# A change to a kernel

A Trainium2 kernel in raw Bass. Each change is traced through the code before it is run; then its result is given, and at the end why.

## The inputs

From the reference program:

~~~python
D_MODEL = 1024
BATCH = 1
SEQ = 128
DEPTH = 1
DEC_BATCH = 1
DEC_SEQ = 512
PAST_LEN = 256
GRID_W = 64
ATT_WIDTH = D_MODEL // 2
CONV_WIDTH = D_MODEL - ATT_WIDTH
HEAD_DIM = 64
N_ATT_HEADS = ATT_WIDTH // HEAD_DIM
CONV_K = 3
WIN_ROWS_MAX = 8
WIN_COLS = 16
COL_BLOCK = 16
KEY_SPAN = COL_BLOCK + WIN_COLS
N_COL_BLOCKS = GRID_W // COL_BLOCK
CTX_Q_BLOCK = 128
N_GROUPS = 4
EXPERTS_PER_GROUP = 4
N_EXPERTS = N_GROUPS * EXPERTS_PER_GROUP
TOP_K = 2
D_EXPERT = D_MODEL // 4
ALPHA = (2 * DEPTH) ** 0.25
BETA = (8 * DEPTH) ** -0.25
LN_EPS = 1e-5
NEG_INF = -1e30
kernel_name = "hybrid_natten_shortconv_hmoe_diffusion_step"
_drawn_inputs = setup_inputs
def setup_inputs(seed: int = 0) -> dict:
    key = jax.random.key(seed)
    ks = jax.random.split(key, 22)
    D = D_MODEL
    mix = ATT_WIDTH + CONV_WIDTH
    def nrm(k, shape, s):
        return s * jax.random.normal(k, shape, jnp.float32)
    return {
        "x_prompt": nrm(ks[0], (BATCH, SEQ, D), 1.0),
        "x_sample": nrm(ks[1], (DEC_BATCH, DEC_SEQ, D), 1.0),
        "cache_k": nrm(ks[2], (DEC_BATCH, DEPTH, N_ATT_HEADS, PAST_LEN, HEAD_DIM), 1.0),
        "cache_v": nrm(ks[3], (DEC_BATCH, DEPTH, N_ATT_HEADS, PAST_LEN, HEAD_DIM), 1.0),
        "c": nrm(ks[4], (DEC_BATCH, D), 1.0),
        "c_ctx": nrm(ks[5], (D,), 1.0),
        "w_ada": nrm(ks[6], (DEPTH, D, 6 * D), 0.5 * D ** -0.5),
        "b_ada": nrm(ks[7], (DEPTH, 6 * D), 0.02),
        "w_in": nrm(ks[8], (DEPTH, D, 3 * ATT_WIDTH + 3 * CONV_WIDTH), D ** -0.5),
        "conv_w": nrm(ks[9], (DEPTH, CONV_K, CONV_WIDTH), CONV_K ** -0.5),
        "rpb": nrm(ks[10], (DEPTH, N_ATT_HEADS, 2 * WIN_ROWS_MAX - 1, 2 * WIN_COLS - 1), 0.1),
        "w_out": nrm(ks[11], (DEPTH, mix, D), BETA * mix ** -0.5),
        "ln1_g": 1.0 + nrm(ks[12], (DEPTH, D), 0.02),
        "ln1_b": nrm(ks[13], (DEPTH, D), 0.02),
        "w_router_group": nrm(ks[14], (DEPTH, D, N_GROUPS), D ** -0.5),
        "b_router_group": nrm(ks[15], (DEPTH, N_GROUPS), 0.01),
        "w_router_expert": nrm(ks[16], (DEPTH, D, N_EXPERTS), D ** -0.5),
        "b_router_expert": nrm(ks[17], (DEPTH, N_EXPERTS), 0.01),
        "w_expert_in": nrm(ks[18], (DEPTH, N_EXPERTS, D, 2 * D_EXPERT), D ** -0.5),
        "w_expert_out": nrm(ks[19], (DEPTH, N_EXPERTS, D_EXPERT, D), BETA * D_EXPERT ** -0.5),
        "ln2_g": 1.0 + nrm(ks[20], (DEPTH, D), 0.02),
        "ln2_b": nrm(ks[21], (DEPTH, D), 0.02),
    }
def setup_inputs(seed=0):
    import zlib
    import numpy as np
    out = dict(_drawn_inputs(seed))
    spreads = {}
    factors = {'cache_k': 8.0,
     'cache_v': 6.845,
     'rpb': 64.0,
     'ln1_g': 2.789,
     'b_router_group': 159.06,
     'b_router_expert': 45.259,
     'ln2_g': 25.804,
     'ln2_b': 23.994,
     'ln1_b': 3.844}
    for name, (base, spread) in spreads.items():
        noise = np.random.default_rng([zlib.crc32(name.encode()), seed]).standard_normal(out[name].shape)
        drawn = base * np.exp(spread * noise) if base else spread * noise
        out[name] = __import__('jax').numpy.asarray(drawn.astype(out[name].dtype))
    for name, factor in factors.items():
        out[name] = (out[name] * factor).astype(out[name].dtype)
    return out
~~~

## The kernel

This version passes the check below. Parts that the changes do not touch are left out, as marked.

~~~python
import concourse.bass as bass
from concourse import mybir
from contextlib import ExitStack
def build(nc, ins, outs):
    fp32 = mybir.dt.float32
    fp32r = mybir.dt.float32r
    i32 = mybir.dt.int32
    ALU = mybir.AluOpType
    ACT = mybir.ActivationFunctionType
    AX = mybir.AxisListType
    NS = ins["x_sample"].shape[1]
    NP = ins["x_prompt"].shape[1]
    D = ins["x_sample"].shape[2]
    TOK = NS + NP
    P = 128
    KD = D // P
    NT = TOK // P
    TS = NS // P
    HEADS, PAST, DH = ins["cache_k"].shape[2:]
    AW = HEADS * DH
    HP = HEADS // 2
    GRID = 64
    ROWS = NS // GRID
    NB, CB, SPAN = 4, 16, 32
    KEY0 = [0, 8, 24, 32]
    KIND = [2, 1, 1, 0]
    LOC = ROWS * SPAN
    NE = ins["w_expert_in"].shape[1]
    NG = 4
    EG = NE // NG
    DE = ins["w_expert_out"].shape[2]
    CH = 512
    HALF = TOK // 2
    ALPHA = 2.0 ** 0.25
    EPS = 1e-5
    CAP = P
    MORE = (2 * TOK) // CAP
    SLOTS = (NE + MORE) * CAP
    NA = 2 * 6
    RP0 = CB
# ... lines 41 to 48 stand in the diff
    C_OVER = C_E128 + NE
    C_TOK = C_OVER + NE
    C_IOTA = C_TOK + NT
    C_BACK = C_IOTA + MORE
    C_CH = C_BACK + P
# ... lines 54 to 56 left out
    with ctx:
        def sb(name, shape, dt=fp32):
            return ctx.enter_context(nc.sbuf_tensor(name, shape, dt))
        def sem(name):
            return ctx.enter_context(nc.semaphore(name))
        act_hi = sb("act_hi", [P, KD * TOK], fp32r)
        act_lo = sb("act_lo", [P, KD * TOK], fp32r)
        w_hi = sb("w_hi", [P, 2, KD * CH], fp32r)
# ... lines 65 to 71 stand in the diff
        cols = sb("cols", [P, P])
# ... lines 73 to 79 stand in the diff
        over_col = sb("over_col", [P, 1], i32)
        slot_i = sb("slot_i", [P, 2, NT], i32)
        PS = ctx.enter_context(nc.psum_tensor("PS", [P, 8, 512], fp32))
        ones = rows
        ident = const[:, C_ID:C_ID + P]
        back = const[:, C_BACK:C_BACK + P]
        tri = const[:, C_TRI:C_TRI + P]
        mask3 = const[:, C_MASK:C_MASK + 3 * SPAN].rearrange("p (a k) -> p a k", a=3)
        def dram(name, shape, dt=fp32):
            return nc.dram_tensor(name, shape, dt, kind="Internal").ap()
        def dap(t, offset, pattern):
            return bass.AP(tensor=t.tensor, offset=offset, ap=pattern)
        v_dram = dram("v_scratch", (NS, AW))
        rp_dram = dram("rpb_padded", (HEADS * DR, RPW))
        bias_dram = dram("bias_windows", (HEADS * CB, 3 * TW))
# ... lines 95 to 98 left out
        qT = g1[:, 0:HP * TOK].rearrange("p (m t) -> p m t", m=HP)
        kT = g1[:, HP * TOK:2 * HP * TOK].rearrange("p (m t) -> p m t", m=HP)
# ... lines 101 to 105 left out
        conv_o = uni[:, 4 * PADW:8 * PADW].rearrange("p (m t) -> p m t", m=4)
        o = 8 * PADW
        bias_t = uni[:, o:o + 3 * TW].rearrange("p (a r k) -> p a r k", a=3, r=DR)
        h_tmp = uni[:, 6700:6700 + 2 * TOK].rearrange("p (b t) -> p b t", b=2)
        rp_pad = uni[:, 8000:8000 + RPW]
        ck_nat = uni[:, 8064:8064 + 2 * AW].rearrange("p (a n) -> p a n", a=2)
        silu_t = uni[:, 9100:9100 + P]
        mod_row = uni[0:4, 9300:9300 + 2 * CH].rearrange("p (b n) -> p b n", b=2)
        stage = uni[:, 5200:5200 + 2 * AW].rearrange("p (b n) -> p b n", b=2)
        vblk = raw[:, 0, :].rearrange("p (j n) -> p j n", j=8)
# ... lines 116 to 123 stand in the diff
        ln1_g = uni[:, 3 * D:4 * D]
        ln1_b = uni[:, 4 * D:5 * D]
        h2_rows = uni[:, 5200:5200 + 2 * D].rearrange("p (b d) -> p b d", b=2)
        ln_t = uni[:, 8 * D:10 * D].rearrange("p (b d) -> p b d", b=2)
        h2_T = uni[:, 10 * D:11 * D].rearrange("p (k t) -> p k t", k=KD)
        rt = uni[:, 9700:11264]
        slot_hot = uni[:, 8192:8192 + 2 * NT * P].rearrange("p (i s) -> p i s", i=2 * NT)
        chunk_ge = uni[:, 7248:7248 + 2 * NT * (NE + MORE + 1)].rearrange("p (i c) -> p i c", i=2 * NT)
        chunk_tok = uni[:, 7520:7520 + 2 * NT * (NE + MORE)].rearrange("p (i c) -> p i c", i=2 * NT)
        raw_o = uni[:, 0:2 * 2 * D].rearrange("p (b n) -> p b n", b=2)
        hg = uni[:, 4096:4096 + 2 * D].rearrange("p (b n) -> p b n", b=2)
        y_sb = uni[:, 6144:6144 + 2 * D].rearrange("p (b n) -> p b n", b=2)
        sil = uni[:, 8192:8192 + 3 * DE].rearrange("p (b n) -> p b n", b=3)
        list_s = uni[:, 9480:9480 + NE + MORE].bitcast(i32)
        slot_f = uni[:, 9510:9510 + 2 * NT].rearrange("p (c t) -> p c t", c=2)
        hgT_hi = act_hi[:, 0:2 * D].rearrange("p (b k t) -> p b k t", b=2, k=KD)
        hgT_lo = act_lo[:, 0:2 * D].rearrange("p (b k t) -> p b k t", b=2, k=KD)
        aT_hi = act_hi[:, 2 * D:2 * D + 4 * P].rearrange("p (b k t) -> p b k t", b=2, k=2)
        aT_lo = act_lo[:, 2 * D:2 * D + 4 * P].rearrange("p (b k t) -> p b k t", b=2, k=2)
        wo_hi = act_hi[:, 2560:2560 + 2 * D].rearrange("p (k n) -> p k n", k=2)
# ... lines 144 to 152 stand in the diff
        std = small[:, 62:64]
        nbias = small[:, 64:66]
        eps = small[:, 66:67]
        w_ada, w_in, w_out = ins["w_ada"][0], ins["w_in"][0], ins["w_out"][0]
        we_in, we_out = ins["w_expert_in"][0], ins["w_expert_out"][0]
# ... lines 158 to 160 left out
        OUT_N = [18, 19]
        NCH = NA + len(IN_N) + len(OUT_N)
# ... lines 163 to 176 left out
        s_raw = [[sem(f"raw_{b}_half_{h}_loaded") for h in range(2)] for b in range(2)]
# ... lines 178 to 180 left out
        s_ar = sem("mod_sums_copied")
        s_at0 = sem("mod_sums_transposed")
# ... lines 183 to 199 left out
        s_kps = sem("k_prompt_staged")
        s_ck = sem("ctx_k_loaded")
        s_ckt = sem("ctx_k_transposed")
        s_cks = sem("ctx_k_ready")
        s_rpz = sem("rpb_pad_zeroed")
        s_rp = sem("rpb_steps")
# ... lines 206 to 212 stand in the diff
        s_chi = sem("conv_hi_ready")
# ... lines 214 to 220 stand in the diff
        s_pt = sem("probs_transposed")
        s_pts = sem("probs_T_ready")
        s_o = sem("att_out_ready")
        s_pn = sem("probs_normed")
        s_mhi = sem("mix_hi_ready")
        s_mlo = sem("mix_lo_ready")
# ... lines 227 to 310 left out
        def _(sp):
# ... lines 312 to 323 left out
            def mod_vector(dst, v, j):
                sp.dma_start(dst.rearrange("p (s c) -> p s c", s=KD),
                             dap(mod_dram, (v * KD * 2 + j) * P, [[0, P], [2 * P, KD], [1, P]])).then_inc(s_vec[j], 16)
# ... lines 327 to 332 left out
            sp.wait_ge(s_wlo, 2 * (OUT_N[0] + 1))
            for b in range(2):
                sp.wait_ge(s_vout[b], 16 * (TS // 2))
            for n in range(NB):
                for j in range(2):
                    src = dap(v_dram, (j * 4 * GRID + KEY0[n]) * AW, [[GRID * AW, 4], [AW, SPAN], [1, AW]])
                    sp.dma_start(vblk[:, 2 * n + j, :], src).then_inc(s_vb, 16)
            sp.wait_ge(s_wlo, E0)
            sp.wait_ge(s_clo, 4)
# ... lines 342 to 356 stand in the diff
                slot = e % 2
                sp.wait_ge(s_wlo, e + E0 - 1)
                if e == 1:
                    sp.wait_ge(s_h2, NT)
                src = we_in[e].rearrange("(k p) n -> p k n", p=P)
                sp.dma_start(raw_slot(slot)[:, 0:4, :], src[:, 0:4, :]).then_inc(s_raw[slot][0], 16)
                if e >= 2:
                    sp.wait_ge(s_wlp, e - 1)
                sp.dma_start(raw_slot(slot)[:, 4:8, :], src[:, 4:8, :]).then_inc(s_raw[slot][1], 16)
# ... lines 366 to 383 left out
            for j in range(2):
                sp.dma_start(fin_v[:, j, :].rearrange("p (s c) -> p s c", s=KD),
                             dap(mod_dram, (3 * KD * 2 + j) * P, [[0, P], [2 * P, KD], [1, P]])).then_inc(s_fv, 16)
            sp.dma_start(fin_v[:, 2, :], dap(ins["ln2_g"], 0, [[0, P], [1, D]])).then_inc(s_fv, 16)
            sp.dma_start(fin_v[:, 3, :], dap(ins["ln2_b"], 0, [[0, P], [1, D]])).then_inc(s_fv, 16)
# ... lines 389 to 395 left out
        def _(pool):
# ... lines 397 to 403 left out
            pool.dma_start(rp_dram, rp_pad[0:HEADS * DR, :]).then_inc(s_rp, 16)
            pool.wait_ge(s_rp, 32)
            for h in range(HEADS):
                for a in range(3):
                    src = dap(rp_dram, h * DR * RPW + RP0 - CB + 8 * a, [[1, CB], [RPW, DR], [1, SPAN]])
                    pool.dma_start(bias_t[CB * h:CB * h + CB, a, :, :], src).then_inc(s_bt, 16)
            pool.dma_start(ck_nat.rearrange("p a (h d) -> p a h d", h=HEADS)[:, 0],
                           ins["cache_k"][0, 0][:, 0:P, :].rearrange("h t d -> t h d")).then_inc(s_ck, 16)
            pool.dma_start(ck_nat.rearrange("p a (h d) -> p a h d", h=HEADS)[:, 1],
                           ins["cache_k"][0, 0][:, P:2 * P, :].rearrange("h t d -> t h d")).then_inc(s_ck, 16)
            pool.dma_start(wr[:, :, 0:NG], ins["w_router_group"][0].rearrange("(k p) n -> p k n", p=P)).then_inc(s_wrl, 16)
            pool.dma_start(wr[:, :, NG:NG + NE], ins["w_router_expert"][0].rearrange("(k p) n -> p k n", p=P)).then_inc(s_wrl, 16)
            pool.dma_start(rb[:, 0:NG], dap(ins["b_router_group"], 0, [[0, P], [1, NG]])).then_inc(s_rb, 16)
            pool.dma_start(rb[:, NG:NG + NE], dap(ins["b_router_expert"], 0, [[0, P], [1, NE]])).then_inc(s_rb, 16)
            pool.wait_ge(s_rows, 1)
            nc.gpsimd.memset(ones[:, :], 1.0).then_inc(s_rpz, 1)
# ... lines 420 to 439 stand in the diff
                                       g1[:, :]).then_inc(s_yz, 16)
            for n, t in enumerate(T_ORDER):
                pool.wait_ge(s_xn, n + 1)
                nc.gpsimd.tensor_tensor(x1[:, t, :], x1[:, t, :], ln1_g, ALU.mult).then_inc(s_plc, 1)
# ... lines 444 to 446 left out
                nc.gpsimd.tensor_tensor(x1[:, t, :], x1[:, t, :], ln1_b, ALU.add).then_inc(s_x1, 1)
# ... lines 448 to 451 left out
            def gather(c, b, col):
                pool.indirect_dma_start(hg[:, b, :], None, h2_dram,
                                        bass.IndirectOffsetOnAxis(ap=col, axis=0)).then_inc(s_hg[b], 16)
# ... lines 455 to 465 left out
            with pool.If(more > 0):
                with pool.Fori(0, more) as i:
                    pool.wait_ge(s_hgt, i + NE)
                    nc.gpsimd.tensor_copy(over_col[:, :], list_s[:, bass.ds(i + NE, 1)]).then_inc(s_ovc, 1)
                    with pool.If(more > 0):
                        pool.wait_ge(s_ovc, i + 1)
                    pool.indirect_dma_start(hg[:, 1, :], None, h2_dram,
                                            bass.IndirectOffsetOnAxis(ap=over_col[:, 0:1], axis=0)).then_inc(s_ovg, 16)
                    pool.wait_ge(s_ya, i + (NE + 1))
                    pool.dma_start(y_dram[bass.ds((i + NE) * CAP, CAP), :], y_sb[:, 1, :]).then_inc(s_ovs, 16)
# ... lines 476 to 480 left out
            def token_rows(n):
                t = T_ORDER[n]
                for c in range(2):
                    pool.indirect_dma_start(fin_y[:, n, c, :], None, y_dram,
                                            bass.IndirectOffsetOnAxis(ap=slot_i[:, c, t:t + 1], axis=0)).then_inc(s_fy[n], 16)
            def gate_rows(n):
# ... lines 487 to 490 left out
                nc.gpsimd.tensor_tensor(y1, y1, fin_v[:, cond_of(T_ORDER[n]), :], ALU.mult).then_inc(s_fm, 1)
# ... lines 492 to 506 left out
        def _(act):
# ... lines 508 to 512 left out
            def split_hi(n, halves=(0, 1)):
                if halves[0] == 0 and n >= 2:
                    w_used(act, n - 2)
                for h in halves:
                    raw_full(act, n, h)
                    half = slice(h * 4 * CH, (h + 1) * 4 * CH)
                    nc.scalar.activation(w_hi[:, n % 2, half], raw[:, n % 2, half], ACT.Copy).then_inc(s_whi, 1)
# ... lines 520 to 532 left out
            for k in range(KD):
# ... lines 534 to 541 left out
                nc.scalar.activation(h_tmp[:, k % 2, NS:TOK], PS[:, 5 + 2 * (k % 2), 0:NP], ACT.Identity,
                                     bias=modc[:, k, 1:2], scale=modc[:, 8 + k, 1:2]).then_inc(s_hp, 1)
# ... lines 544 to 550 left out
            def evac(i):
# ... lines 552 to 555 left out
                if w == 0:
                    nc.scalar.activation(conv_y[:, m, 1:1 + HALF], PS[:, b, 0:HALF], ACT.Copy)
                    nc.scalar.activation(conv_y[:, m, 1 + HALF:1 + NS], PS[:, b + 1, 0:NS - HALF], ACT.Copy)
                    nc.scalar.activation(conv_y[:, m, 2 + NS:2 + TOK], PS[:, b + 1, NS - HALF:HALF], ACT.Copy).then_inc(s_acc_a, 1)
                elif w == 4:
# ... lines 561 to 565 left out
                    nc.scalar.activation(qT[:, m, NS:TOK], PS[:, b + 1, NS - HALF:HALF], ACT.Copy,
                                         scale=DH ** -0.5).then_inc(s_acc_a, 1)
                elif w == 5:
                    nc.scalar.activation(kT[:, m, 0:HALF], PS[:, b, 0:HALF], ACT.Copy)
                    nc.scalar.activation(kT[:, m, HALF:TOK], PS[:, b + 1, 0:HALF], ACT.Copy).then_inc(s_acc_a, 1)
                else:
# ... lines 572 to 576 left out
                    nc.scalar.activation(stage[:, t % 2, :], PS[:, b, :], ACT.Copy).then_inc(s_acc_a, 1)
                    act.wait_ge(s_acc_a, i - 7)
                    if t < TS:
                        act.dma_start(v_dram[t * P:(t + 1) * P, :], stage[:, t % 2, :]).then_inc(s_vout[t % 2], 16)
                    else:
                        act.dma_start(outs["new_v"][0, 0].rearrange("h s d -> s h d"),
                                      stage[:, t % 2, :].rearrange("p (h d) -> p h d", h=HEADS)).then_inc(s_cache, 16)
            for w in range(6):
# ... lines 585 to 598 left out
                elif w == 4:
                    act.wait_ge(s_mrow, 1)
                    nc.scalar.activation(cols[0:64, :], PS[0:64, 7, 0:P], ACT.Copy).then_inc(s_mrs, 1)
                    act.wait_ge(s_mrs, 1)
                    act.dma_start(mod_dram, cols[0:64, :]).then_inc(s_mrd, 16)
            def prompt_k():
                act.wait_ge(s_kp, 1)
                act.wait_ge(s_vout[1], 32)
                nc.scalar.activation(stage[:, 1, :], PS[:, 6, :], ACT.Copy).then_inc(s_kps, 1)
                act.wait_ge(s_kps, 1)
                act.dma_start(outs["new_k"][0, 0].rearrange("h s d -> s h d"),
                              stage[:, 1, :].rearrange("p (h d) -> p h d", h=HEADS)).then_inc(s_cache, 16)
            def conv_hi(m):
                if m == 0:
                    act.wait_ge(s_acc_d, 8)
# ... lines 614 to 638 stand in the diff
                    d4 = h_hi[:, g, 0:NS].rearrange("p (r n c) -> p n r c", n=NB, r=ROWS)
                    for n in range(NB):
                        a = nc.scalar.activation(d4[:, n], s4[:, n], ACT.Copy)
# ... lines 642 to 660 stand in the diff
                if n >= 1:
                    act.wait_ge(s_lg, n)
                else:
                    act.wait_ge(s_mlo, HP + 1)
                nc.scalar.activation(h2_T[:, 0:4, :], PS[:, 4, :].rearrange("p (k t) -> p k t", k=4), ACT.Copy)
                nc.scalar.activation(h2_T[:, 4:8, :], PS[:, 5, :].rearrange("p (k t) -> p k t", k=4), ACT.Copy).then_inc(s_h2c, 1)
            def root(n):
                act.wait_ge(s_var, n + 1)
                nc.scalar.activation(std[:, n % 2:n % 2 + 1], mv[:, n % 2, 1:2], ACT.Sqrt, bias=eps).then_inc(s_std, 1)
            def normed(n):
                act.wait_ge(s_nb, n + 1)
                nc.scalar.activation(x1[:, T_ORDER[n], :], ln_t[:, n % 2, :], ACT.Identity, bias=nbias[:, n % 2:n % 2 + 1],
                                     scale=rstd[:, n % 2:n % 2 + 1]).then_inc(s_xn, 1)
# ... lines 674 to 679 left out
            def expert_whi(e, h):
# ... lines 681 to 687 left out
                nc.scalar.activation(w_hi[:, b, half], raw[:, b, half], ACT.Copy).then_inc((s_whi, s_whp)[h], 1)
            def expert_ohi(e):
# ... lines 690 to 693 left out
                nc.scalar.activation(wo_hi, raw_o[:, b, :].rearrange("p (k n) -> p k n", k=2), ACT.Copy).then_inc(s_ohi, 1)
            def gathered_hi(c, b):
# ... lines 696 to 698 left out
                nc.scalar.activation(hgT_hi[:, b, :, :], PS[:, 2:4, :].rearrange("p a (k t) -> p (a k) t", k=4),
                                     ACT.Copy).then_inc(s_ghi, 1)
            def half_tanh(c, b):
                act.wait_ge(s_hid, c + 1)
                nc.scalar.activation(sil[:, 0, :], PS[:, b, 0:DE], ACT.Tanh, scale=0.5).then_inc(s_ex, 1)
            def act_hi_copy(c, b):
                act.wait_ge(s_at, c + 1)
                nc.scalar.activation(aT_hi[:, b, :, :], PS[:, 4, 0:2 * P].rearrange("p (k t) -> p k t", k=2), ACT.Copy).then_inc(s_ahi, 1)
            def y_copy(c):
# ... lines 708 to 711 left out
                nc.scalar.activation(y_sb[:, b, :], PS[:, 6:8, :].rearrange("p a n -> p (a n)"), ACT.Copy).then_inc(s_ya, 1)
# ... lines 713 to 775 left out
        def _(dve):
            chain = [0]
            def link(ins_):
                chain[0] += 1
                ins_.then_inc(s_dv, 1)
                dve.wait_ge(s_dv, chain[0])
# ... lines 782 to 791 left out
            def split_lo(n, halves=(0, 1)):
                for h in halves:
                    half = slice(h * 4 * CH, (h + 1) * 4 * CH)
                    dve.wait_ge(s_whi, 2 * n + h + 1)
                    V.tensor_tensor(w_lo[:, n % 2, half], raw[:, n % 2, half], w_hi[:, n % 2, half].bitcast(fp32),
                                    ALU.subtract).then_inc(s_wlo, 1)
            def mod_columns(bank, first, end):
                src = PS[:, bank, 0:4 * (end - first)].rearrange("p (s j) -> p s j", j=4)
# ... lines 800 to 808 left out
            for k in range(KD + 1):
                if k < KD:
# ... lines 811 to 815 left out
                    V.tensor_scalar(h_tmp[:, k % 2, 0:NS], PS[:, b, :], modc[:, 8 + k, 0:1], modc[:, k, 0:1], ALU.mult, ALU.add).then_inc(s_h, 1)
# ... lines 817 to 822 left out
            dve.wait_ge(s_bt, 16 * 3 * HEADS)
# ... lines 824 to 832 left out
            for m in range(4):
# ... lines 834 to 838 left out
                V.tensor_tensor(conv_y[:, m, 2 + NS:2 + TOK], PS[:, b + 1, NS - HALF:HALF],
                                conv_y[:, m, 2 + NS:2 + TOK], ALU.mult).then_inc(s_acc_d, 1)
# ... lines 841 to 843 left out
            for m in range(4):
# ... lines 845 to 853 left out
                V.tensor_tensor(conv_o[:, m, 2 + NS:2 + TOK], PS[:, b + 1, NS - HALF:HALF],
                                conv_o[:, m, 2 + NS:2 + TOK], ALU.mult).then_inc(s_acc_d, 1)
# ... lines 856 to 859 left out
            dve.wait_ge(s_at0, NA)
# ... lines 861 to 863 left out
            for j in range(2):
                a = V.tensor_copy(ck_T[:, 2 * j:2 * j + 2, :], PS[:, 4 + j, :].rearrange("p (m t) -> p m t", m=2))
            a.then_inc(s_cks, 1)
            split_lo(18)
            def conv_lo(m):
                dve.wait_ge(s_chi, m + 1)
# ... lines 870 to 897 stand in the diff
                if g < HP:
                    s4 = src.rearrange("p (n r c) -> p n r c", n=NB, r=ROWS)
                    for n in range(NB):
                        hh = h_hi[:, g, 0:NS].rearrange("p (r n c) -> p n r c", n=NB, r=ROWS)[:, n]
                        ll = h_lo[:, g, 0:NS].rearrange("p (r n c) -> p n r c", n=NB, r=ROWS)[:, n]
                        a = V.tensor_tensor(ll, s4[:, n], hh.bitcast(fp32), ALU.subtract)
                    a.then_inc(s_mlo, 1)
# ... lines 905 to 921 stand in the diff
                b = n % 2
                for j in range(2):
                    a = V.bn_stats(stat[:, b, 6 * j:6 * j + 6], t_[:, j * CH:(j + 1) * CH])
                link(a)
                V.bn_aggr(mv[:, b, :], stat[:, b, :]).then_inc(s_var, 1)
            def inverse(n):
                b = n % 2
                dve.wait_ge(s_std, n + 1)
                link(V.reciprocal(rstd[:, b:b + 1], std[:, b:b + 1]))
# ... lines 931 to 934 left out
            for n, t in enumerate(T_ORDER):
# ... lines 936 to 952 left out
                V.tensor_tensor(row, PS[:, b:b + 2, :].rearrange("p a n -> p (a n)"), gate_a[:, j, :], ALU.mult).then_inc(s_mor, 1)
# ... lines 954 to 957 left out
                V.tensor_scalar(nbias[:, n % 2:n % 2 + 1], mv[:, n % 2, 0:1], rstd[:, n % 2:n % 2 + 1], -1.0, ALU.mult,
                                ALU.mult).then_inc(s_nb, 1)
                scaled(h2_rows[:, n % 2, :], row, n, lin_a[:, j, :], lin_b[j]).then_inc(s_h2, 1)
# ... lines 961 to 1033 left out
            src = ov
            for i in range(4):
# ... lines 1036 to 1038 left out
                src = dst
# ... lines 1040 to 1153 left out
        def _(pe):
            T = nc.tensor
# ... lines 1156 to 1188 left out
            for k in range(KD):
# ... lines 1190 to 1195 left out
                T.transpose(PS[:, b + 1, 0:P], x_nat[:, TS, k * P:(k + 1) * P], ident).then_inc(s_xt, 1)
            def project(w, m):
# ... lines 1198 to 1202 left out
                for k in range(KD):
# ... lines 1204 to 1214 left out
                    for h in range(2):
                        out = PS[:, 2 * (i % 2) + h, 0:HALF]
                        sl = slice(h * HALF, (h + 1) * HALF)
                        mm = T.matmul(out, b, h_hi[:, k, sl], start=False, stop=l)
                mm.then_inc(s_acc, 1)
            def project_v(t):
# ... lines 1221 to 1225 left out
                for k in range(KD):
                    if t == 0 and k % 4 == 0:
                        pe.wait_ge(s_wlo, 2 * n + k // 4 + 1)
                    mm = three(PS[:, 2 * (i % 2), :], h_hi[:, k, ts], h_lo[:, k, ts], wh[:, k, :], wl[:, k, :], k == 0, k == KD - 1)
                mm.then_inc(s_acc, 1)
            for w in range(6):
                for m in range(NT if w == 3 else 4):
# ... lines 1233 to 1238 left out
                    if w == 5 and m == 1:
                        pe.wait_ge(s_mod, 2)
                        T.transpose(PS[0:64, 7, 0:P], modc[:, 16:48, :].rearrange("p s j -> p (s j)"), ident).then_inc(s_mrow, 1)
# ... lines 1242 to 1245 left out
                elif w == 4:
                    pe.wait_ge(s_ck, 32)
                    pe.wait_ge(s_ar, NA)
                    for m in range(HP):
                        for j in range(2):
# ... lines 1251 to 1320 stand in the diff
                    pe.wait_ge(s_mor, n - 1)
                ts = slice(t * P, (t + 1) * P)
                for c in range(2):
                    wh, wl = w_slot(w_hi, OUT_N[c]), w_slot(w_lo, OUT_N[c])
                    for k in range(KD):
                        if n >= 1 and c == 1 and k == KD // 2:
                            turn_h2(n - 1)
                        mm = three(PS[:, 2 * (n % 2) + c, :], h_hi[:, k, ts], h_lo[:, k, ts], wh[:, k, :], wl[:, k, :],
                                   k == 0, k == KD - 1)
                mm.then_inc(s_mo, 1)
            def turn_h2(n):
# ... lines 1332 to 1334 left out
                for k in range(KD):
                    mm = T.transpose(PS[:, 4 + k // 4, (k % 4) * P:(k % 4 + 1) * P], h2_rows[:, n % 2, k * P:(k + 1) * P], ident)
                mm.then_inc(s_h2t, 1)
            def router(n):
                t = T_ORDER[n]
                pe.wait_ge(s_h2c, n + 1)
                for k in range(KD):
                    mm = T.matmul(PS[:, 6, t * (NG + NE):(t + 1) * (NG + NE)], h2_T[:, k, :], wr[:, k, :],
                                  start=(k == 0), stop=(k == KD - 1))
                mm.then_inc(s_lg, 1)
            pe.wait_ge(s_mlo, HP + 1)
# ... lines 1346 to 1358 left out
            for s in range(NT):
                mm = T.matmul(PS[:, 7, (s + 1) * NE:(NT + 1) * NE], ones[:, :],
                              oh[:, s, :].unsqueeze(1).to_broadcast([P, NT - s, NE]), start=False, stop=(s == NT - 1))
            mm.then_inc(s_pos, 1)
            def turn_rows(c, b, over=False):
# ... lines 1364 to 1369 left out
                for k in range(KD):
                    mm = T.transpose(PS[:, 2 + k // 4, (k % 4) * P:(k % 4 + 1) * P], hg[:, b, k * P:(k + 1) * P], ident)
                mm.then_inc(s_hgt, 1)
            def up_half(c, b, h):
# ... lines 1374 to 1381 left out
                for k in range(4 * h, 4 * h + 4):
                    mm = three(PS[:, b, :], hgT_hi[:, b, k, :], hgT_lo[:, b, k, :], wh[:, k, :], wl[:, k, :], k == 0, k == KD - 1)
                if h == 1:
                    mm.then_inc(s_hid, 1)
            def down(c, b):
# ... lines 1387 to 1390 left out
                for h in range(2):
                    for k in range(2):
                        mm = three(PS[:, 6 + h, :], aT_hi[:, b, k, :], aT_lo[:, b, k, :], wo_hi[:, k, h * CH:(h + 1) * CH],
                                   wo_lo[:, k, h * CH:(h + 1) * CH], k == 0, k == 1)
                mm.then_inc(s_y, 1)
            def turn_act(c, b):
# ... lines 1397 to 1399 left out
                for k in range(2):
                    mm = T.transpose(PS[:, 4, k * P:(k + 1) * P], sil[:, 2, k * P:(k + 1) * P], ident)
                mm.then_inc(s_at, 1)
            for i in range(2 * NT):
                if i % NT == 0:
                    pe.wait_ge(s_hot, i // NT + 1)
                mm = T.matmul(PS[:, 5, 0:NE + MORE], slot_hot[:, i, :], chunk_tok[:, i, :], start=(i == 0), stop=(i == 2 * NT - 1))
# ... lines 1407 to 1427 left out
def constants():
    import numpy as np
    P, NE, CAP, NT, MORE, SPAN, CB, NS = 128, 16, 128, 5, 10, 32, 16, 8
    ident = np.eye(P, dtype=np.float32)
# ... lines 1432 to 1453 left out
def kernel(**inputs):
# ... lines 1455 to 1463 left out
    for name in _INS + ["const"]:
        a = arrays[f"in_{name}"]
        ins[name] = nc.dram_tensor(f"in_{name}", a.shape, _mybir.dt.from_np(a.dtype), kind="ExternalInput").ap()
# ... lines 1467 to 1471 left out
~~~

## The check

Each version is built for the chip and then run in the instruction-level simulator with its race detector on. The run must end, and the outputs must be finite and agree with the reference within bounds. A version can fail by a data race, a semaphore race, a deadlock, NaN or inf, wrong values, a read of memory that it has not written, or a refusal by the build. The simulator fills memory that was never written with NaN and refuses most reads of bytes that still belong to an earlier tile.

## Change 1, to the kernel above

~~~diff
--- before.py
+++ after.py
@@ -41,8 +41,9 @@
     RPW = 64
     DR = 2 * ROWS - 1
     TW = DR * SPAN
-    UNITS = 2 * HP * NB
-    NU = UNITS + 2
+    PAIRS = HP * NB
+    NV = PAIRS + 1
+    UNI = 11600
     C_ID, C_TRI, C_MASK = 0, P, 2 * P
     C_RANK = C_MASK + 3 * SPAN
     C_E128 = C_RANK + NG
@@ -65,7 +66,7 @@
         w_lo = sb("w_lo", [P, 2, KD * CH], fp32r)
         raw = sb("raw", [P, 2, KD * CH])
         g1 = sb("g1", [P, NT * D])
-        uni = sb("uni", [P, 11760])
+        uni = sb("uni", [P, UNI])
         cond_r = sb("cond_r", [P, KD, 4], fp32r)
         const = sb("const", [P, C_END])
         rows = sb("rows", [P, P])
@@ -73,7 +74,7 @@
         modc = sb("modc", [P, 6 * KD, 2])
         wr = sb("wr", [P, KD, NG + NE])
         logits = sb("logits", [P, NT, NG + NE])
-        small = sb("small", [P, 96])
+        small = sb("small", [P, 104])
         gates = sb("gates", [P, 2, NT])
         rb = sb("rb", [P, NG + NE])
         over_i = sb("over_i", [P, 1 + MORE], i32)
@@ -116,8 +117,10 @@
         ctx_v = uni[:, 0:2 * AW].rearrange("p (j n) -> p j n", j=2)
         ck_T = uni[:, 2 * AW:2 * AW + HP * PAST].rearrange("p (m t) -> p m t", m=HP)
         bias_s = uni[:, 6224:6224 + 2 * 3 * LOC].rearrange("p (b a n) -> p b a n", b=2, a=3)
-        prob = uni[:, 7760:7760 + 3 * 512].rearrange("p (b n) -> p b n", b=3)
-        prob_T = uni[:, 9296:9296 + 1024].rearrange("p (b n) -> p b n", b=2)
+        prob = uni[:, 7760:7760 + 4 * 512].rearrange("p (b n) -> p b n", b=4)
+        prob_T = [[uni[:, 9808:9808 + 512], uni[:, 10320:10320 + 512]], [uni[:, 2048:2048 + 512], uni[:, 10832:10832 + 512]]]
+        NO_BIAS = 11344
+        no_bias = uni[:, NO_BIAS:NO_BIAS + PAST]
         gate_a = raw[:, 1, 0:2 * D].rearrange("p (j d) -> p j d", j=2)
         lin_a = raw[:, 1, 2 * D:4 * D].rearrange("p (j d) -> p j d", j=2)
         lin_b = [uni[:, 0:D], uni[:, 2 * D:3 * D]]
@@ -144,9 +147,9 @@
         wo_lo = act_lo[:, 2560:2560 + 2 * D].rearrange("p (k n) -> p k n", k=2)
         fin_v = raw[:, 0, :].rearrange("p (a d) -> p a d", a=4)
         fin_y = uni[:, 0:NT * 2 * D].rearrange("p (n a d) -> p n a d", n=NT, a=2)
-        nmax = small[:, 0:8].rearrange("p (b n) -> p b n", b=2)
-        rsum = small[:, 8:24].rearrange("p (b n) -> p b n", b=4)
-        rinv = small[:, 24:32].rearrange("p (b n) -> p b n", b=2)
+        nmax = small[:, 68:84].rearrange("p (b n) -> p b n", b=2)
+        rsum = small[:, 8:24].rearrange("p (b n) -> p b n", b=2)
+        rinv = small[:, 84:100].rearrange("p (b n) -> p b n", b=2)
         stat = small[:, 32:56].rearrange("p (b n) -> p b n", b=2)
         mv = small[:, 56:60].rearrange("p (b n) -> p b n", b=2)
         rstd = small[:, 60:62]
@@ -206,7 +209,8 @@
         s_bt = sem("bias_window_loaded")
         s_bm = sem("bias_masked")
         s_bd = sem("bias_stored")
-        s_bias = [sem("bias_head_loaded_0"), sem("bias_head_loaded_1")]
+        s_bias = [sem(f"bias_kind_{a}_loaded") for a in range(3)]
+        s_nb0 = sem("no_bias_zeroed")
         s_mrow = sem("mod_rows_transposed")
         s_mrs = sem("mod_rows_staged")
         s_mrd = sem("mod_rows_stored")
@@ -214,7 +218,7 @@
         s_clo = sem("conv_lo_ready")
         s_vb = sem("v_blocks_loaded")
         s_cv = sem("ctx_v_loaded")
-        s_s = sem("scores_ready")
+        s_s = sem("scores_of_pair_ready")
         s_nm = sem("row_max_ready")
         s_dv = sem("vector_chain")
         s_p = sem("probs_ready")
@@ -342,15 +346,15 @@
             sp.wait_ge(s_mrd, 16)
             mod_vector(gate_a[:, 1, :], 0, 1)
             mod_vector(lin_a[:, 1, :], 2, 1)
-            mod_vector(lin_b[1], 1, 1)
             sp.dma_start(ln1_g, dap(ins["ln1_g"], 0, [[0, P], [1, D]])).then_inc(s_vec[1], 16)
             sp.dma_start(ln1_b, dap(ins["ln1_b"], 0, [[0, P], [1, D]])).then_inc(s_vec[1], 16)
             mod_vector(gate_a[:, 0, :], 0, 0)
             mod_vector(lin_a[:, 0, :], 2, 0)
             sp.wait_ge(s_yz, 32)
-            sp.wait_ge(s_o, NU)
+            sp.wait_ge(s_o, NV)
             sp.wait_ge(s_kps, 1)
             sp.dma_start(x1[:, NT - 1, :], ins["x_prompt"][0]).then_inc(s_xr[1], 16)
+            mod_vector(lin_b[1], 1, 1)
             mod_vector(lin_b[0], 1, 0)
             sp.dma_start(x1[:, 0:TS, :], ins["x_sample"][0].rearrange("(t p) d -> p t d", p=P)).then_inc(s_xr[0], 16)
             def expert_in(e):
@@ -420,20 +424,22 @@
             pool.wait_ge(s_bm, 1)
             pool.dma_start(bias_dram, bias_t.rearrange("p a r k -> p (a r k)")).then_inc(s_bd, 16)
             pool.wait_ge(s_bd, 16)
-            def load_bias(h):
-                if h >= 2:
-                    pool.wait_ge(s_nm, NB * (h - 1))
-                for a in range(3):
-                    src = dap(bias_dram, h * CB * 3 * TW + a * TW,
+            def load_bias(g, a, last_use):
+                if g >= 1:
+                    pool.wait_ge(s_nm, 2 * (NB * (g - 1) + last_use) + 2)
+                for side in range(2):
+                    src = dap(bias_dram, (2 * g + side) * CB * 3 * TW + a * TW,
                               [[SPAN, ROWS], [3 * TW, CB], [1, LOC]])
-                    pool.dma_start(bias_s[:, h % 2, a, :], src).then_inc(s_bias[h % 2], 16)
+                    pool.dma_start(bias_s[:, side, a, :], src).then_inc(s_bias[a], 16)
             pool.wait_ge(s_acc_d, 8)
             for j in range(2):
                 pool.dma_start(ctx_v[:, j, :].rearrange("p (h d) -> p h d", h=HEADS),
                                ins["cache_v"][0, 0][:, j * P:(j + 1) * P, :].rearrange("h t d -> t h d")).then_inc(s_cv, 16)
-            for h in range(HEADS):
-                load_bias(h)
-                if h == 2:
+            for g in range(HP):
+                load_bias(g, 2, 0)
+                load_bias(g, 1, 2)
+                load_bias(g, 0, 3)
+                if g == 1:
                     for j in range(2):
                         r0 = (NE + j * MORE // 2) * CAP
                         pool.dma_start(y_dram[r0:r0 + MORE // 2 * CAP, :].rearrange("(p a) d -> p (a d)", p=P),
@@ -614,25 +620,32 @@
                     act.wait_ge(s_acc, SUM0[6])
                 nc.scalar.activation(h_hi[:, 4 + m, 0:NS], conv_o[:, m, 1:1 + NS], ACT.Copy)
                 nc.scalar.activation(h_hi[:, 4 + m, NS:TOK], conv_o[:, m, 2 + NS:2 + TOK], ACT.Copy).then_inc(s_chi, 1)
-            def exps(u):
-                act.wait_ge(s_nm, u + 1)
-                if u >= 3:
-                    act.wait_ge(s_pt, u - 2)
-                if u < UNITS:
-                    nc.scalar.activation(prob[:, u % 3, :], PS[:, u % 2, :], ACT.Exp, bias=nmax[:, u % 2, 0:1],
-                                         accum_out=rsum[:, u % 4, 0:1]).then_inc(s_p, 1)
+            def exps(v, side):
+                act.wait_ge(s_nm, 2 * v + side + 1)
+                if v >= 2:
+                    act.wait_ge(s_pt, v - 1)
+                b, bank = 2 * (v % 2) + side, 2 * (v % 2) + side
+                if v < PAIRS:
+                    nc.scalar.activation(prob[:, b, :], PS[:, bank, :], ACT.Exp, scale=-1.0,
+                                         bias=nmax[:, v % 2, 4 * side:4 * side + 1],
+                                         accum_out=rsum[:, v % 2, 4 * side:4 * side + 1]).then_inc(s_p, 1)
                 else:
                     for j in range(4):
-                        a = nc.scalar.activation(prob[:, u % 3, j * P:(j + 1) * P], PS[:, u % 2, j * P:(j + 1) * P], ACT.Exp,
-                                                 bias=nmax[:, u % 2, j:j + 1], accum_out=rsum[:, u % 4, j:j + 1])
+                        i = 4 * side + j
+                        a = nc.scalar.activation(prob[:, b, j * P:(j + 1) * P], PS[:, bank, j * P:(j + 1) * P], ACT.Exp,
+                                                 bias=nmax[:, v % 2, i:i + 1], accum_out=rsum[:, v % 2, i:i + 1])
                     a.then_inc(s_p, 1)
-            def copy_pt(u):
-                act.wait_ge(s_pt, u + 1)
-                if u >= 2:
-                    act.wait_ge(s_o, u - 1)
-                nc.scalar.activation(prob_T[:, u % 2, :], PS[:, 2 + u % 2, :], ACT.Copy).then_inc(s_pts, 1)
+            def copy_pt(v):
+                act.wait_ge(s_pt, v + 1)
+                if v >= 2:
+                    act.wait_ge(s_o, v - 1)
+                if v % 2 == 0:
+                    nc.scalar.activation(uni[:, 9808:9808 + 1024], PS[:, 4:6, :].rearrange("p a n -> p (a n)"), ACT.Copy).then_inc(s_pts, 1)
+                else:
+                    nc.scalar.activation(prob_T[1][0], PS[:, 4, :], ACT.Copy)
+                    nc.scalar.activation(prob_T[1][1], PS[:, 5, :], ACT.Copy).then_inc(s_pts, 1)
             def mix_hi(g):
-                act.wait_ge(s_o, 8 * (g + 1) if g < HP else NU)
+                act.wait_ge(s_o, NB * (g + 1) if g < HP else NV)
                 src = PS[:, 6 + g % 2, :]
                 if g < HP:
                     s4 = src.rearrange("p (n r c) -> p n r c", n=NB, r=ROWS)
@@ -642,19 +655,20 @@
                     a.then_inc(s_mhi, 1)
                 else:
                     nc.scalar.activation(h_hi[:, 0:HP, NS:TOK], src.rearrange("p (m t) -> p m t", m=HP), ACT.Copy).then_inc(s_mhi, 1)
-            for u in range(NU + 2):
-                if u < NU:
-                    exps(u)
-                if u == 0:
+            for v in range(NV + 2):
+                if v < NV:
+                    exps(v, 0)
+                    exps(v, 1)
+                if v == 0:
                     prompt_k()
-                if u >= 2:
-                    copy_pt(u - 2)
-                if u in (4, 6):
-                    split_hi(OUT_N[1], ((u - 4) // 2,))
-                if u in (8, 10, 12, 14):
-                    conv_hi((u - 8) // 2)
-                if u >= 4 and (u - 4) % 8 == 7 and u - 4 < UNITS:
-                    mix_hi((u - 4) // 8)
+                if 1 <= v <= NV:
+                    copy_pt(v - 1)
+                if v in (2, 3):
+                    split_hi(OUT_N[1], (v - 2,))
+                if v in (4, 5, 6, 7):
+                    conv_hi(v - 4)
+                if v >= 6 and (v - 6) % NB == 0 and v - 6 < PAIRS:
+                    mix_hi((v - 6) // NB)
             mix_hi(HP)
             def h2_copy(n):
                 act.wait_ge(s_h2t, n + 1)
@@ -870,28 +884,32 @@
                 V.tensor_tensor(h_lo[:, 4 + m, 0:NS], conv_o[:, m, 1:1 + NS], h_hi[:, 4 + m, 0:NS].bitcast(fp32), ALU.subtract)
                 V.tensor_tensor(h_lo[:, 4 + m, NS:TOK], conv_o[:, m, 2 + NS:2 + TOK],
                                 h_hi[:, 4 + m, NS:TOK].bitcast(fp32), ALU.subtract).then_inc(s_clo, 1)
-            def softmax_max(u):
-                dve.wait_ge(s_s, u + 1)
-                if u >= 2:
-                    dve.wait_ge(s_p, u - 1)
-                if u < UNITS:
-                    h, n = u // NB, u % NB
-                    if n == 0:
-                        dve.wait_ge(s_bias[h % 2], 48 * (h // 2 + 1))
-                    link(V.tensor_tensor(PS[:, u % 2, 0:LOC], PS[:, u % 2, 0:LOC], bias_s[:, h % 2, KIND[n], :], ALU.add))
-                    V.tensor_reduce(nmax[:, u % 2, 0:1], PS[:, u % 2, :], AX.X, ALU.max, negate=True).then_inc(s_nm, 1)
+            def bias_and_max(v, side):
+                dve.wait_ge(s_s, v + 1)
+                bank = 2 * (v % 2) + side
+                if v < PAIRS:
+                    g, n = v // NB, v % NB
+                    if side == 0 and n != 2:
+                        dve.wait_ge(s_bias[KIND[n]], 32 * (g + 1))
+                    at = 6224 + (3 * side + KIND[n]) * LOC
+                    rows_b = bass.AP(tensor=uni, offset=at, ap=[[UNI, P], [NO_BIAS - at, 2], [1, LOC]])
+                    s2 = PS[:, bank, :].rearrange("p (a k) -> p a k", a=2)
+                    V.tensor_tensor_reduce(out=s2, in0=s2, in1=rows_b, scale=-1.0, scalar=3.0e38, op0=ALU.add, op1=ALU.min,
+                                           accum_out=nmax[:, v % 2, 4 * side:4 * side + 1]).then_inc(s_nm, 1)
                 else:
-                    V.tensor_reduce(nmax[:, u % 2, :], PS[:, u % 2, :].rearrange("p (j t) -> p j t", j=4), AX.X, ALU.max,
-                                    negate=True).then_inc(s_nm, 1)
-            def norm_probs(u):
-                dve.wait_ge(s_p, u + 1)
-                if u < UNITS:
-                    link(V.reciprocal(rinv[:, u % 2, 0:1], rsum[:, u % 4, 0:1]))
-                    V.tensor_scalar(prob[:, u % 3, :], prob[:, u % 3, :], rinv[:, u % 2, 0:1], None, ALU.mult).then_inc(s_pn, 1)
+                    V.tensor_reduce(nmax[:, v % 2, 4 * side:4 * side + 4], PS[:, bank, :].rearrange("p (j t) -> p j t", j=4),
+                                    AX.X, ALU.max, negate=True).then_inc(s_nm, 1)
+            def norm_probs(v, side):
+                dve.wait_ge(s_p, 2 * v + side + 1)
+                b, c = 2 * (v % 2) + side, 4 * side
+                if v < PAIRS:
+                    link(V.reciprocal(rinv[:, v % 2, c:c + 1], rsum[:, v % 2, c:c + 1]))
+                    a = V.tensor_scalar(prob[:, b, :], prob[:, b, :], rinv[:, v % 2, c:c + 1], None, ALU.mult)
                 else:
-                    link(V.reciprocal(rinv[:, u % 2, :], rsum[:, u % 4, :]))
-                    p4 = prob[:, u % 3, :].rearrange("p (j t) -> p j t", j=4)
-                    V.tensor_tensor(p4, p4, rinv[:, u % 2, :].unsqueeze(2).to_broadcast([P, 4, P]), ALU.mult).then_inc(s_pn, 1)
+                    link(V.reciprocal(rinv[:, v % 2, c:c + 4], rsum[:, v % 2, c:c + 4]))
+                    p4 = prob[:, b, :].rearrange("p (j t) -> p j t", j=4)
+                    a = V.tensor_tensor(p4, p4, rinv[:, v % 2, c:c + 4].unsqueeze(2).to_broadcast([P, 4, P]), ALU.mult)
+                a.then_inc(s_pn, 1)
             def mix_lo(g):
                 dve.wait_ge(s_mhi, g + 1)
                 src = PS[:, 6 + g % 2, :]
@@ -905,17 +923,21 @@
                 else:
                     V.tensor_tensor(h_lo[:, 0:HP, NS:TOK], src.rearrange("p (m t) -> p m t", m=HP),
                                     h_hi[:, 0:HP, NS:TOK].bitcast(fp32), ALU.subtract).then_inc(s_mlo, 1)
-            for u in range(NU + 1):
-                if u < NU:
-                    softmax_max(u)
-                if u >= 1:
-                    norm_probs(u - 1)
-                if u in (5, 7):
-                    split_lo(OUT_N[1], ((u - 5) // 2,))
-                if u in (9, 11, 13, 15):
-                    conv_lo((u - 9) // 2)
-                if u >= 5 and (u - 5) % 8 == 7 and u - 5 < UNITS:
-                    mix_lo((u - 5) // 8)
+            dve.wait_ge(s_ar, NA)
+            dve.wait_ge(s_at0, NA)
+            link(V.memset(no_bias, 0.0))
+            for v in range(NV + 2):
+                if v < NV:
+                    bias_and_max(v, 0)
+                    bias_and_max(v, 1)
+                    norm_probs(v, 0)
+                    norm_probs(v, 1)
+                if v in (2, 3):
+                    split_lo(OUT_N[1], (v - 2,))
+                if v in (4, 5, 6, 7):
+                    conv_lo(v - 4)
+                if v >= 6 and (v - 6) % NB == 0 and v - 6 < PAIRS:
+                    mix_lo((v - 6) // NB)
             mix_lo(HP - 1)
             mix_lo(HP)
             def moments(t_, n):
@@ -1251,70 +1273,72 @@
                             mm = T.transpose(PS[:, 4 + m // 2, (2 * (m % 2) + j) * P:(2 * (m % 2) + j + 1) * P],
                                              ck_nat[:, j, m * P:(m + 1) * P], ident)
                     mm.then_inc(s_ckt, 1)
-            def scores(u):
-                if u >= 2:
-                    pe.wait_ge(s_p, u - 1)
-                if u < UNITS:
-                    h, n = u // NB, u % NB
-                    g, r = h // 2, (h % 2) * DH
-                    q = qT[r:r + DH, g, n * P:(n + 1) * P]
-                    keys = kT[r:r + DH, g, 0:NS].rearrange("p (w c) -> p w c", c=GRID)[:, :, KEY0[n]:KEY0[n] + SPAN]
-                    T.matmul(PS[:, u % 2, 0:LOC], q, keys, start=True, stop=True)
-                    T.matmul(PS[:, u % 2, LOC:LOC + PAST], q, ck_T[r:r + DH, g, :], start=True, stop=True).then_inc(s_s, 1)
+            def scores(v):
+                if v >= 2:
+                    pe.wait_ge(s_p, 2 * (v - 2) + 2)
+                bank = 2 * (v % 2)
+                if v < PAIRS:
+                    g, n = v // NB, v % NB
+                    for r in (0, DH):
+                        q = qT[r:r + DH, g, n * P:(n + 1) * P]
+                        keys = kT[r:r + DH, g, 0:NS].rearrange("p (w c) -> p w c", c=GRID)[:, :, KEY0[n]:KEY0[n] + SPAN]
+                        T.matmul(PS[:, bank + r // DH, 0:LOC], q, keys, start=True, stop=True)
+                    for r in (0, DH):
+                        q = qT[r:r + DH, g, n * P:(n + 1) * P]
+                        mm = T.matmul(PS[:, bank + r // DH, LOC:LOC + PAST], q, ck_T[r:r + DH, g, :], start=True, stop=True)
                 else:
                     for j in range(4):
-                        h = 2 * j + u - UNITS
-                        g, r = h // 2, (h % 2) * DH
-                        mm = T.matmul(PS[:, u % 2, j * P:(j + 1) * P], qT[r:r + DH, g, NS:TOK], kT[r:r + DH, g, NS:TOK],
-                                      start=True, stop=True)
-                    mm.then_inc(s_s, 1)
-            def turn(u):
-                pe.wait_ge(s_pn, u + 1)
-                if u >= 2:
-                    pe.wait_ge(s_pts, u - 1)
-                for j in range(4):
-                    mm = T.transpose(PS[:, 2 + u % 2, j * P:(j + 1) * P], prob[:, u % 3, j * P:(j + 1) * P],
-                                     back if u < UNITS else ident)
+                        for r in (0, DH):
+                            mm = T.matmul(PS[:, bank + r // DH, j * P:(j + 1) * P], qT[r:r + DH, j, NS:TOK], kT[r:r + DH, j, NS:TOK],
+                                          start=True, stop=True)
+                mm.then_inc(s_s, 1)
+            def turn(v):
+                if v >= 1:
+                    pe.wait_ge(s_pts, v)
+                for side in range(2):
+                    pe.wait_ge(s_pn, 2 * v + side + 1)
+                    for j in range(4):
+                        mm = T.transpose(PS[:, 4 + side, j * P:(j + 1) * P], prob[:, 2 * (v % 2) + side, j * P:(j + 1) * P],
+                                         back if v < PAIRS else ident)
                 mm.then_inc(s_pt, 1)
-            def values(u):
-                pe.wait_ge(s_pts, u + 1)
-                if u < UNITS:
-                    h, n = u // NB, u % NB
-                    g, r = h // 2, (h % 2) * DH
-                    if u % 8 == 0 and g >= 2:
+            def values(v):
+                pe.wait_ge(s_pts, v + 1)
+                if v == 0:
+                    pe.wait_ge(s_kps, 1)
+                if v < PAIRS:
+                    g, n = v // NB, v % NB
+                    if n == 0 and g >= 2:
                         pe.wait_ge(s_mlo, g - 1)
                     for j in range(4):
-                        v = vblk[:, 2 * n + j, h * DH:(h + 1) * DH] if j < 2 else ctx_v[:, j - 2, h * DH:(h + 1) * DH]
-                        mm = T.matmul(PS[r:r + DH, 6 + g % 2, n * P:(n + 1) * P], v, prob_T[:, u % 2, j * P:(j + 1) * P],
-                                      start=(j == 0), stop=(j == 3))
-                    mm.then_inc(s_o, 1)
+                        for side in range(2):
+                            h, r = 2 * g + side, side * DH
+                            vals = vblk[:, 2 * n + j, h * DH:(h + 1) * DH] if j < 2 else ctx_v[:, j - 2, h * DH:(h + 1) * DH]
+                            mm = T.matmul(PS[r:r + DH, 6 + g % 2, n * P:(n + 1) * P], vals, prob_T[v % 2][side][:, j * P:(j + 1) * P],
+                                          start=(j == 0), stop=(j == 3))
                 else:
-                    if u == UNITS:
-                        pe.wait_ge(s_mlo, HP - 1)
-                    r = (u - UNITS) * DH
+                    pe.wait_ge(s_mlo, HP - 1)
                     for j in range(4):
-                        h = 2 * j + u - UNITS
-                        mm = T.matmul(PS[r:r + DH, 6, j * P:(j + 1) * P], stage[:, 0, h * DH:(h + 1) * DH],
-                                      prob_T[:, u % 2, j * P:(j + 1) * P], start=True, stop=True)
-                    mm.then_inc(s_o, 1)
+                        for side in range(2):
+                            h, r = 2 * j + side, side * DH
+                            mm = T.matmul(PS[r:r + DH, 6, j * P:(j + 1) * P], stage[:, 0, h * DH:(h + 1) * DH],
+                                          prob_T[v % 2][side][:, j * P:(j + 1) * P], start=True, stop=True)
+                mm.then_inc(s_o, 1)
             pe.wait_ge(s_cks, 1)
             pe.wait_ge(s_mrs, 1)
             acc_read(pe, SUM0[6] - 1)
             pe.wait_ge(s_vb, 128)
             pe.wait_ge(s_cv, 32)
-            for u in range(NU + 3):
-                if u < NU:
-                    scores(u)
-                if u == 1:
+            for v in range(NV + 2):
+                if v < NV:
+                    scores(v)
+                if v == 0:
                     for m in range(HP):
                         mm = T.transpose(PS[:, 6, m * P:(m + 1) * P], kT[:, m, NS:TOK], ident)
                     mm.then_inc(s_kp, 1)
-                if u == 3:
-                    pe.wait_ge(s_kps, 1)
-                if 2 <= u < NU + 2:
-                    turn(u - 2)
-                if u >= 3:
-                    values(u - 3)
+                if 1 <= v <= NV:
+                    turn(v - 1)
+                if v >= 2:
+                    values(v - 2)
             def mix_out(n):
                 t = T_ORDER[n]
                 if n >= 2:
~~~

### Trace

1. Hunks in order.
- Constants: UNITS/NU become PAIRS=HP*NB=16 and NV=17; UNI=11600. `uni` shrinks from 11760 and `small` grows to 104.
- Views: `prob` has four 512-blocks at 7760..9808. `prob_T` sits at 9808..10832 (even v), and at 2048..2560 plus 10832..11344 (odd v). `no_bias` is 11344..11600. nmax is 68:84, rsum 8:24, rinv 84:100.
- Semaphores: `s_bias` is per kind; `s_nb0` is new.
- SP: the lin_b[1] load moves behind `s_o, NV`.
- Pool: bias loads per head pair and kind.
- ACT: exps, copy_pt and loop positions. DVE: fused bias/min, norm, loop positions. PE: scores in banks 0-3, turns in 4-5, values in 6-7.

2. Space. prob ends at 7760+2048=9808; the next pieces end at 10832, 11344 and 11600, without overlap. bias_s is 6224+1536=7760. conv_y indexes up to 2+TOK=642, so 4*PADW is at least 2568 and 2048..2560 lies inside conv_y. Its last readers are DVE taps before `s_acc_d` 8. PE waits `s_cv, 32`, and Pool issued those DMAs after `pool.wait_ge(s_acc_d, 8)`, so copy_pt(1), reached through s_pt, comes later. Lines that might view uni above 11344 are left out.

3. lin_b[1] is uni[2048:3072], overlapping prob_T[1][0]. The move behind `sp.wait_ge(s_o, NV)` puts it after values(15), the last odd reader. The s_vec[1] total is unchanged at five DMAs.

4. Bias loads. KIND=[2,1,1,0]: kind 2 is last used at n=0, kind 1 at n=2, kind 0 at n=3, as passed. For g=1, a=1 the wait is 2*(0+2)+2=6, meaning both sides of v=2 are done. DVE waits 32*(g+1), two DMAs per kind per g, and the next pair of that kind is issued only after an s_nm that follows the wait. No partial count can satisfy it. For g=3, a=0 the wait is 24, reached at v=11. The y_dram DMA from g1 now follows s_nm 8, later than before.

5. Fused vector op. `rows_b` has dim 0 step 11600, the tensor's row. Second step: side 1 kind 2 gives at=6224+5*256=7504, step 3840, last element 11599. It stays in the partition, as the Trainium skill (SBUF) requires of later dims. Of the inputs only in0 is in PSUM; in1 is SBUF and the output fp32. Taking scale as applied to in0+in1, out=-(s+b) and the accumulator is min=-max; exp(-out+nmax)=exp(s+b-max). A -1e30 mask gives 1e30, below 3.0e38. The skill does not describe the method's argument semantics.

6. PE rules. In scores, row tile 0 writes bank 2*(v%2) and row tile 64 the bank after it, at every v, prompt included. Do different row tiles share a bank? No. In values, two groups are open together in bank 6+g%2, on partitions 0-63 and 64-127. The Trainium skill (PSUM) says `first_mm` clears bits only over the written quadrants, so neither clears the other.

7. Buffer reuse. scores(2) waits s_p 2, both exps of v=0. exps(2) waits s_pt 1, turn(0). turn(1) waits s_pts 1, copy_pt(0). copy_pt(2) waits s_o 1, values(0). rsum slot 0 at v=2 is rewritten after s_nm 5, which DVE issues behind norm_probs(0). values(0) waits s_kps before overwriting bank 6.

8. Progress. A first trip: DVE raises s_nm to 2, ACT raises s_p to 2, DVE norms raise s_pn to 2; PE turns it in iteration 1, ACT copies at v=1, PE multiplies in iteration 2. A middle trip: mix_hi(0) at v=6 needs s_o 4, from values(3) in PE iteration 5, which needs copy_pt(3) at ACT v=4. values(8) in iteration 10 needs s_mlo 1, from DVE v=6. values(16) in iteration 18 needs s_mlo 3, from DVE v=14. No cycle.

9. Last trips of the loops. ACT: `range(NV + 2)` is 0..18; `(v - 6) % NB == 0 and v - 6 < PAIRS` holds at v=6, 10, 14, 18, giving mix_hi(0..3), then `mix_hi(HP)`: five increments of s_mhi.
DVE has the same range and condition, so it too runs mix_lo(0), (1), (2), (3) inside the loop; v=18 gives (18-6)//4=3. After the loop stand `mix_lo(HP - 1)` and `mix_lo(HP)`. Was that so before? The old DVE loop ran u=0..34 with hits at 12, 20, 28 only, so the explicit call was the single mix_lo(3). Now mix_lo(3) runs twice.

10. Effect on s_mlo. Each mix_lo ends in `.then_inc(s_mlo, 1)`: 1, 2, 3 in the loop, 4 at v=18, 5 at the repeat, 6 at mix_lo(HP). The repeat itself writes the same differences; its `s_mhi` wait of 4 is already met. A consumer is `pe.wait_ge(s_mlo, HP + 1)`, which is 5. It was met only by mix_lo(HP); it can now be met by the repeated mix_lo(3).

11. What is exposed? mix_lo(HP) writes `h_lo[:, 0:HP, NS:TOK]`, and ACT's mix_hi(HP) writes the matching h_hi. PE's mix_out reads `h_hi[:, k, ts]` and `h_lo[:, k, ts]`. If T_ORDER puts the prompt tile first or second, nothing orders that read behind mix_lo(HP), nor behind mix_hi(HP), because the fifth increment precedes the DVE wait on s_mhi 5. From n=2 on, `pe.wait_ge(s_mor, n - 1)` follows DVE work issued behind mix_lo(HP). T_ORDER itself is left out. SP loads gate_a[:,1], lin_a[:,1], the prompt x1 tile (s_xr[1]) and lin_b[1] ahead of their index-0 partners, which points to the prompt tile first.

12. Timing. The fifth increment fires as the repeat ends; DVE then starts mix_lo(HP) while PE starts its first matmuls on the same columns. The overlap is real, not only formal.

13. Weighing. Allocation, bias, softmax and slot reuse close. The surplus s_mlo increment is certain; the unordered read of h_lo against DVE's write rests on the prompt tile standing early in the order, which the load order supports. The forecast is a data race on h_lo (and h_hi) prompt columns, flagged before any comparison of values.

Verdict before the run: it fails with a data race (chance of passing: 14 in 100).

### Result

The version failed with a data race.

~~~text
RaceCondition: Single-core race (core 0)
WRITE(act_lo) without proper synchronization with prior op WRITE(act_lo) which is DVE instruction #266, but this WRITE is only synchronized with DVE instructions through #265.
Prior Instruction I-1975 : DVE TensorTensor wait:S[mix_hi_ready]>=4 out=[dt.float32r@act_lo_set+1920:[[5120, 128], [64, 8], [1, 16]]] in=[dt.float32@PS_set+3584:[[4096, 128], [1, 128]], dt.float32@act_hi_set+1920:[[5120, 128], [64, 8], [1, 16]]] op=AluOpType.subtract 
Current Instruction I-1980 : DVE TensorTensor wait:S[mix_hi_ready]>=4 out=[dt.float32r@act_lo_set+1920:[[5120, 128], [64, 8], [1, 16]]] in=[dt.float32@PS_set+3584:[[4096, 128], [1, 128]], dt.float32@act_hi_set+1920:[[5120, 128], [64, 8], [1, 16]]] op=AluOpType.subtract 
~~~

## Trying a fix

Step 9 found the repeated `mix_lo(HP - 1)`. I-1975 and I-1980 are its two copies, both waiting `mix_hi_ready` for 4 and writing act_lo at offset 1920. The message flags this unordered rewrite itself, before the surplus s_mlo count of step 10 could matter.

~~~diff
--- before.py
+++ after.py
@@ -939,5 +939,4 @@
                 if v >= 6 and (v - 6) % NB == 0 and v - 6 < PAIRS:
                     mix_lo((v - 6) // NB)
-            mix_lo(HP - 1)
             mix_lo(HP)
             def moments(t_, n):
~~~

The loop already reaches mix_lo(3) at v=18, so each part of h_lo is written once. s_mlo counts four pairs and then the prompt, so `HP + 1` again means all five are done. The waits in values need at most 3 and still close without a cycle. What remains is risk from later phases, whose lines are partly left out: views of uni and small, and the moved lin_b[1] load, could hide a second fault. Chance of passing: 86 in 100.

The patched version passed the check.

The run confirms that the second mix_lo(3) was the fault reported and that the waits still close; the patched version was not run on a chip. For the check the patch cures the fault, and it removes the surplus increment too. It gives up nothing of the change. No other printed place needs mending. I-1975 and I-1980 are each one of four writes in their call, not a whole copy. That each part of h_lo is written once holds for the parts that the mix_lo calls write, in this phase only: `project_v` already reads h_lo earlier in the kernel.

## Why change 1 failed

The rule comes from the message: for the check, a later Vector write to the same bytes must be ordered behind the earlier Vector write by a wait or an explicit drain, even with equal values. The shared wait is on an ACT increment, which says nothing about the first write. Before the change, the DVE loop hit only at 12, 20 and 28, so the explicit call was the only mix_lo(3) and no such pair existed.

On a chip. This kernel was not run on a chip.

The trace in hindsight. The deciding step was 9, which found mix_lo(3) issued twice; the root is right, the forecast pair is not. Step 10 passed over the reported pair with "The repeat itself writes the same differences": true of the values, but the message objects to exactly that rewrite. Step 13's "a data race on h_lo (and h_hi) prompt columns" misses it, since the reported writes lie in the sample columns of g = 3. Steps 11 to 13 rest on the left-out T_ORDER, and step 12's "The overlap is real" is a guess that no run tested. The surplus increment does follow from the code: six in all, so `HP + 1` = 5 can be met early. The patched version has five, the last from mix_lo(HP). Step 2 on the views above 11344 rests on left-out lines; the passing run shows no race there.

To carry over, for the check. When a software-pipelined loop's range or hit condition is rewritten, list the hits again together with the explicit calls behind the loop. Check a block issued twice first for its two writes to the same bytes with no wait between, then for its surplus semaphore increment.
